# A change to a kernel

A Trainium2 kernel in Tile for eight cores. Each change is traced through the code before it is run; then its result is given, and at the end why.

## The inputs

From the reference program:

~~~python
D_MODEL = 1024
BATCH = 1
SEQ = 1024
DEPTH = 2
DEC_BATCH = 1
DEC_SEQ = 1024
PAST_LEN = 128
N_GROUPS = 4
GROUP_W = D_MODEL // N_GROUPS
HEAD_DIM = 64
CONV_A_W = 3
MLA_HEADS = GROUP_W // HEAD_DIM
MLA_NOPE = 64
MLA_ROPE = 32
MLA_V = GROUP_W // MLA_HEADS
MLA_Q_RANK = 3 * D_MODEL // 16
MLA_KV_RANK = D_MODEL // 8
ROPE_THETA = 10000.0
CONV_C_W = 31
SWA_HEADS = GROUP_W // HEAD_DIM
SWA_KV_HEADS = 2
SWA_G = SWA_HEADS // SWA_KV_HEADS
WINDOW = 128
BLOCK = 128
N_BUCKETS = 32
MAX_DIST = 128
EPS = 1e-6
NEG = -1e30
IN_SIZES = (
    GROUP_W, GROUP_W, GROUP_W, GROUP_W,
    MLA_Q_RANK, MLA_KV_RANK, MLA_ROPE, GROUP_W,
    GROUP_W, GROUP_W, GROUP_W,
    SWA_HEADS * HEAD_DIM, SWA_KV_HEADS * HEAD_DIM,
    SWA_KV_HEADS * HEAD_DIM, GROUP_W,
)
IN_WIDTH = sum(IN_SIZES)
kernel_name = "hybrid_parallel_group_encoder"
_drawn_inputs = setup_float32
def setup_float32(seed: int = 0) -> dict:
    key = jax.random.key(0)
    ks = jax.random.split(key, 20)
    f = jnp.float32
    nrm = lambda k, shape, sc: jax.random.normal(k, shape, f) * sc
    return {
        "x_prompt": jax.random.normal(ks[0], (BATCH, SEQ, D_MODEL), f),
        "x_sample": jax.random.normal(ks[1], (DEC_BATCH, DEC_SEQ, D_MODEL), f),
        "g_pre": 1.0 + nrm(ks[2], (DEPTH, D_MODEL), 0.01),
        "g_post": 1.0 + nrm(ks[3], (DEPTH, D_MODEL), 0.01),
        "w_in": nrm(ks[4], (DEPTH, D_MODEL, IN_WIDTH), D_MODEL ** -0.5),
        "w_out": nrm(ks[5], (DEPTH, N_GROUPS * GROUP_W, D_MODEL), (N_GROUPS * GROUP_W) ** -0.5),
        "conv_a_w": nrm(ks[6], (DEPTH, CONV_A_W, GROUP_W), CONV_A_W ** -0.5),
        "conv_a_b": nrm(ks[7], (DEPTH, GROUP_W), 0.01),
        "mla_g_q": 1.0 + nrm(ks[8], (DEPTH, MLA_Q_RANK), 0.01),
        "mla_w_q_up": nrm(ks[9], (DEPTH, MLA_Q_RANK, MLA_HEADS * (MLA_NOPE + MLA_ROPE)), MLA_Q_RANK ** -0.5),
        "mla_g_kv": 1.0 + nrm(ks[10], (DEPTH, MLA_KV_RANK), 0.01),
        "mla_w_kv_up": nrm(ks[11], (DEPTH, MLA_KV_RANK, MLA_HEADS * (MLA_NOPE + MLA_V)), MLA_KV_RANK ** -0.5),
        "conf_w_dw": nrm(ks[12], (DEPTH, CONV_C_W, GROUP_W), CONV_C_W ** -0.5),
        "conf_b_dw": nrm(ks[13], (DEPTH, GROUP_W), 0.01),
        "conf_ln_g": 1.0 + nrm(ks[14], (DEPTH, GROUP_W), 0.01),
        "conf_ln_b": nrm(ks[15], (DEPTH, GROUP_W), 0.01),
        "conf_w_pw": nrm(ks[16], (DEPTH, GROUP_W, GROUP_W), GROUP_W ** -0.5),
        "swa_sink": nrm(ks[17], (DEPTH, SWA_HEADS), 0.5),
        "rel_bias": nrm(ks[18], (N_BUCKETS, SWA_HEADS), 0.5),
    }
def setup_float32(seed=0):
    import zlib
    import numpy as np
    out = dict(_drawn_inputs(seed))
    spreads = {}
    factors = {'g_post': 5.161,
     'conv_a_b': 5.527,
     'mla_g_q': 8.0,
     'mla_g_kv': 8.0,
     'conf_b_dw': 4.748,
     'conf_ln_g': 7.963,
     'conf_ln_b': 8.0,
     'swa_sink': 64.0}
    for name, (base, spread) in spreads.items():
        noise = np.random.default_rng([zlib.crc32(name.encode()), seed]).standard_normal(out[name].shape)
        drawn = base * np.exp(spread * noise) if base else spread * noise
        out[name] = __import__('jax').numpy.asarray(drawn.astype(out[name].dtype))
    for name, factor in factors.items():
        out[name] = (out[name] * factor).astype(out[name].dtype)
    return out
def setup_inputs():
    return {k: jnp.asarray(v).astype(jnp.bfloat16) for k, v in setup_float32(0).items()}
~~~

## The kernel

This version passes the check below. Parts that the changes do not touch are left out, as marked.

~~~python
import math
import numpy as np
import ml_dtypes
import concourse.bass as bass
from concourse import mybir
from concourse.replica_groups import get_cc_xor_peer_info
dt = mybir.dt
F32, F32R, F16, BF16, I32 = dt.float32, dt.float32r, dt.float16, dt.bfloat16, dt.int32
AF = mybir.ActivationFunctionType
OP = mybir.AluOpType
AX = mybir.AxisListType
GROUPS = [list(range(8))]
D = 1024
NK = 8
EPS = 1e-6
NEG = -1e30
QS = 96.0 ** -0.5
AB, AC, AH, AG = 0, 256, 512, 768
BQ, BG = 1024, 1376
CVA, CVB, CG = 1632, 1888, 2144
DQ, DK, DV, DG = 2400, 2656, 2784, 2912
R_DW, R_DWB, R_LNG, R_LNB, R_CAW, R_CAB = 0, 62, 64, 66, 68, 74
WARM = 84
M_LO, M_KT, M_V, M_UE, M_AE, M_SZ = 256, 512, 768, 1024, 1084, 1088
def input_shard_spec():
    rows = ("core_b", "hbm")
    return {"x_prompt": (None, rows, None), "x_sample": (None, rows, None)}
def _t5_buckets(rel):
    half, max_exact = 16, 8
    n = np.abs(rel)
    large = max_exact + (np.log(np.maximum(n, 1) / max_exact) / math.log(128 / max_exact) * (half - max_exact)).astype(np.int32)
    large = np.minimum(large, half - 1)
    return (rel > 0).astype(np.int32) * half + np.where(n < max_exact, n, large).astype(np.int32)
def _tables():
    inv = (10000.0 ** (-np.arange(0, 32, 2, dtype=np.float32) / 32)).astype(np.float32)
    ang = np.arange(1024, dtype=np.float32)[:, None] * inv[None, :]
    cos, sin = np.cos(ang).astype(np.float32), np.sin(ang).astype(np.float32)
    qt = np.zeros((4, 128, 2, 256), np.float32)
    kt = np.zeros((4, 128, 2, 2, 32), np.float32)
    for b in range(4):
        r = slice(b * 256, b * 256 + 256)
        c2 = np.concatenate([cos[r], cos[r]], 1).T
        s2 = np.concatenate([sin[r], sin[r]], 1).T
        qt[b, :, 0] = np.tile(c2, (4, 1)) * QS
        qt[b, :, 1] = np.tile(s2, (4, 1)) * QS
        for t in range(2):
            rr = slice(b * 256 + t * 128, b * 256 + t * 128 + 128)
            kt[b, :, t, 0] = np.concatenate([cos[rr], cos[rr]], 1)
            kt[b, :, t, 1] = np.concatenate([-sin[rr], sin[rr]], 1)
    mask = np.zeros((8, 128, 4), np.float32)
    for c in range(8):
        left, right = c % 4 != 0, c % 4 != 3
        mask[c, :, 0] = float(left)
        mask[c, :, 1] = float(right)
        mask[c, :, 2] = 0.0 if left else NEG
        mask[c, :, 3] = 0.0 if right else NEG
    rel = np.arange(512) - 255
    oh = np.zeros((33, 512), np.float32)
    oh[_t5_buckets(rel), np.arange(512)] = 1.0
    oh[32] = np.where(np.abs(rel) <= 128, 0.0, NEG)
    ident = np.eye(128, dtype=np.float32)
    return qt, kt, mask, oh.astype(ml_dtypes.bfloat16), ident, ident[::-1].copy().astype(ml_dtypes.bfloat16)
def kernel(tc, ins, outs):
    nc = tc.nc
    V, S, G, T, SP = nc.vector, nc.scalar, nc.gpsimd, nc.tensor, nc.sync
    NOSYNC = mybir.DependencyInfo(mybir.DependencyClass.NoSync, mybir.DependencyReason.DATA)
    first = {}
    def mm(out, lhsT, rhs, bank, start=False, stop=False):
        key = id(bank)
        is_first = key not in first
        i = T.matmul(out, lhsT, rhs, start=is_first, stop=stop, skip_group_check=True)
        if is_first:
            first[key] = (i, bank)
        else:
            tc.add_manual_dep(i.ins, first[key][0].ins.name, NOSYNC, reason="bank start")
        return i
    qt_np, kt_np, mask_np, oh_np, id_np, anti_np = _tables()
    qt_d = nc.inline_tensor(qt_np, name="tqt")
# ... lines 79 to 83 left out
    btab = nc.dram_tensor("btab", [4, 512], BF16)
    spid = SP.partition_id()
    gpid = G.partition_id()
    apid = S.partition_id()
    vpid = V.partition_id()
    stream = vpid // 4
    astream = apid // 4
    base = stream * 4
    sbase = (spid // 4) * 4
    left = (vpid + 7) % 8
    right = (vpid + 1) % 8
    with tc.sbuf_pool(name="c", bufs=1) as cp, tc.sbuf_pool(name="w", bufs=1) as wp, \
            tc.sbuf_pool(name="r", bufs=2) as rp, tc.psum_pool(name="ps", bufs=3) as pp:
        def bank(tag="p"):
            return pp.tile([128, 512], F32, name="b" + tag, tag=tag, bufs={"p": 3, "s": 3, "o": 2}[tag])
        wcols = {}
        def load_w(l, name, lo, n, eng):
            if n == 256:
                t = wp.tile([128, NK, n], BF16, name="wcol", tag="wcol", bufs=5)
            else:
                t = wp.tile([128, NK, n], BF16, name="w_" + name)
            eng.dma_start(t[:], ins["w_in"][l, :, lo:lo + n].rearrange("(k p) n -> p k n", p=128))
            wcols[name] = t
        GROUPS_W = [("B", BQ, 352), ("Dkv", DK, 256), ("Cvb", CVB, 256), ("Cva", CVA, 256), ("Ah", AH, 256), ("Ac", AC, 256),
                    ("Dq", DQ, 256), ("Ag", AG, 256), ("Ab", AB, 256), ("Dg", DG, 256), ("Cg", CG, 256), ("Bg", BG, 256)]
        order = tc.manual_schedule(engines={mybir.EngineType.SP, mybir.EngineType.Activation, mybir.EngineType.Pool})
        order.__enter__()
        xr = cp.tile([128, 2, D], F32, name="xr")
        xx = rp.tile([128, 2, 2, D], BF16, name="xx", tag="gather", bufs=1)
        idf = cp.tile([128, 128], F32, name="idf")
        stA = cp.tile([4, 256], BF16, name="stA")
        stB = rp.tile([76, 256], BF16, name="stB", tag="cv", bufs=1)
        msk = cp.tile([128, 4], F32, name="msk")
        ktab = cp.tile([128, 2, 2, 32], F32, name="ktab")
        qtab = cp.tile([128, 2, 256], F32, name="qtab")
        gpre = wp.tile([128, D], BF16, name="gpre")
        V.memset(stA[:], 0.0)
        SP.dma_start(xx[:, 0, 0], ins["x_prompt"][0, 0:128])
        S.dma_start(xx[:, 1, 0], ins["x_sample"][0, 0:128])
        SP.dma_start(gpre[:], ins["g_pre"][0:1, :].broadcast_to([128, D]))
        S.dma_start(idf[:], id_d[:, :])
        G.dma_start(msk[:], mask_d[bass.ds(gpid, 1)].rearrange("o p c -> p (o c)"))
        G.dma_start(stA[0:2, 0:192], ins["mla_g_q"][:, :])
        G.dma_start(stA[2:4, 0:128], ins["mla_g_kv"][:, :])
        load_w(0, "B", BQ, 352, SP)
        SP.dma_start(xx[:, 0, 1], ins["x_prompt"][0, 128:256])
        S.dma_start(xx[:, 1, 1], ins["x_sample"][0, 128:256])
        load_w(0, *GROUPS_W[1], SP)
        b4 = spid % 4
        SP.dma_start(ktab[:], kt_d[bass.ds(b4, 1)].rearrange("o p t c d -> p (o t) c d"))
        onesb = cp.tile([128, 128], BF16, name="onesb")
        V.memset(onesb[:], 1.0)
        wb = bank("o")
        for i in range(WARM):
            mm(wb[:, 0:128], onesb[:], onesb[:], wb)
        onesc = cp.tile([128, 128], BF16, name="onesc")
        V.memset(onesc[:], 1.0 / 256)
        mhalf = cp.tile([128, 8], F32, name="mhalf")
        V.memset(mhalf[:], -0.5)
        act0 = cp.tile([128, 1], F32, name="act0")
        S.activation(act0[:], mhalf[:, 0:1], AF.Tanh)
        order.__exit__(None, None, None)
        ss = [rp.tile([128, 2], F32, name="ss") for t in range(2)]
        ssv = []
        for t in range(2):
            xa = xx[:, bass.ds(astream, 1), t, 0:512].rearrange("p o d -> p (o d)")
            xv = xx[:, bass.ds(stream, 1), t, 512:1024].rearrange("p o d -> p (o d)")
            junk = rp.tile([128, 512], BF16, name="junk", tag="th")
            S.activation(junk[:], xa, AF.Square, scale=1.0 / 32, accum_out=ss[t][:, 0:1])
            jv = rp.tile([128, 512], BF16, name="jv", tag="tm")
            V.tensor_tensor_reduce(jv[:], xv, xv, 1.0 / 1024, EPS, OP.mult, OP.add, ss[t][:, 1:2])
            v = rp.tile([128, 1], F32, name="ssv")
            V.tensor_tensor(v[:], ss[t][:, 0:1], ss[t][:, 1:2], OP.add)
            ssv.append(v)
            V.tensor_copy(xr[:, t], xx[:, bass.ds(stream, 1), t].rearrange("p o d -> p (o d)"))
        idb = cp.tile([128, 128], BF16, name="idb")
        PA = cp.tile([128, 2, 4], F32, name="PA")
        idr = cp.tile([128, 128], F32R, name="idr")
        id16 = cp.tile([128, 128], F16, name="id16")
        msg = cp.tile([128, M_SZ], F16, name="msg")
        kTx = cp.tile([128, 512], F16, name="kTx")
        vpd = cp.tile([128, 4, 2, 192], F16, name="vpd")
        qpad = cp.tile([128, 4, 256], F16, name="qpad")
        ux = cp.tile([128, 2, 286], F16, name="ux")
        wx = cp.tile([128, 2, 258], F32, name="wx")
        Kt = cp.tile([128, 4, 1024], F32R, name="Kt")
        Qt = cp.tile([128, 4, 256], F32R, name="Qt")
        Qn = cp.tile([96, 4, 256], F32R, name="Qn")
        Vt = cp.tile([128, 8, 4, 128], F16, name="Vt")
        mz = cp.tile([128, 2, 4, 32], F32R, name="mz")
        PT = cp.tile([128, 2, 76], F32, name="PT")
        PW = cp.tile([128, 2, 62], BF16, name="PW")
        PTh = cp.tile([128, 2, 76], F32, name="PTh")
        sinkb = cp.tile([128, 8], BF16, name="sinkb")
        rb = cp.tile([33, 4], BF16, name="rb")
        oh = rp.tile([33, 512], BF16, name="oh", tag="a1p", bufs=1)
        bsb = rp.tile([4, 512], BF16, name="bsb", tag="a2p", bufs=1)
        anti = rp.tile([128, 128], BF16, name="anti", tag="zh")
        bias = cp.tile([128, 2, 4, 384], BF16, name="bias")
        hank = wp.tile([128, 4, 384], BF16, name="hank", tag="wout")
        sinks = cp.tile([128, 2, 2, 4], F32, name="sinks")
        def late_setup():
            V.tensor_copy(idb[:], idf[:])
            b = bank()
# ... lines 188 to 193 left out
            V.tensor_copy(PT[:].rearrange("p c r -> p (c r)"), b[:, 0:152])
            V.tensor_scalar(PTh[:], PT[:], 0.5, None, OP.mult)
            V.tensor_copy(PW[:], PTh[:, :, 0:62])
            V.tensor_copy(idr[:], idf[:])
# ... lines 198 to 201 left out
            S.dma_start(btab[:, :], bsb[:])
            S.dma_start(hank[:], bass.AP(btab, 0, [[1, 128], [512, 4], [1, 384]]))
            for t in range(2):
                V.tensor_copy(sinks[:, :, t, :], sinkb[:].rearrange("p (l h) -> p l h", l=2))
        def bias_setup():
            for h in range(4):
                tb = bank()
                mm(tb[:, 0:384], anti[:], hank[:, h], tb)
                S.copy(bias[:, 0, h], tb[:, 0:384])
                V.tensor_copy(bias[:, 1, h], bias[:, 0, h])
            V.tensor_scalar(bias[:, 0, :, 0:128], bias[:, 0, :, 0:128], msk[:, 2:3], None, OP.add)
            V.tensor_scalar(bias[:, 1, :, 256:384], bias[:, 1, :, 256:384], msk[:, 3:4], None, OP.add)
        def pow_half(v, n, name):
            o = rp.tile([128, n], F32, name=name)
            i = G.tensor_tensor(o[:], v, mhalf[:, 0:n], OP.pow)
            return o, i
        rpow = [None]
        def rms_pow(sums, name):
            v = rp.tile([128, 1], F32, name=name + "_v")
            G.tensor_scalar(v[:], sums[:, 0:1], sums[:, 1:2], EPS, OP.add, OP.add)
            return pow_half(v[:], 1, name)
        def rms_newton(sums, name):
            v = rp.tile([128, 1], F32, name=name + "_v")
            y = rp.tile([128, 1], F32, name=name)
            z = rp.tile([128, 1], F32, name=name + "_z")
            V.tensor_scalar(v[:], sums[:, 0:1], sums[:, 1:2], EPS, OP.add, OP.add)
            V.tensor_scalar(z[:].bitcast(I32), v[:].bitcast(I32), 1, None, OP.logical_shift_right)
            V.tensor_scalar(y[:].bitcast(I32), z[:].bitcast(I32), -1, 0x5f3759df, OP.mult, OP.add)
            for _ in range(3):
                V.scalar_tensor_tensor(z[:], y[:], y[:], v[:], OP.mult, OP.mult)
                V.tensor_scalar(z[:], z[:], -0.5, 1.5, OP.mult, OP.add)
                V.tensor_tensor(y[:], y[:], z[:], OP.mult)
            return y
        def tr(out, src, b):
            key = id(b)
            i = T.transpose(out, src, idf[:])
            if key not in first:
                first[key] = (i, b)
            return i
        def new_h():
            return (rp.tile([128, NK, 256], F16, name="hT", bufs=1),
                    rp.tile([128, NK, 256], F16, name="hL", tag="hL", bufs=1))
        def xT(t, hT, hL, g):
            ts = slice(t * 128, (t + 1) * 128)
            if g is gpre:
                rstd, rpow[0] = pow_half(ssv[t][:], 1, "rstd")
            else:
                rstd, rpow[0] = rms_pow(ss[t], "rstd")
            xn = xns[:, t]
            for kq in range(2):
                hs = slice(kq * 512, kq * 512 + 512)
                V.scalar_tensor_tensor(xn[:, hs], xr[:, t, hs], rstd[:], g[:, hs], OP.mult, OP.mult)
                b = bank("o")
                for j in range(4):
                    k = kq * 4 + j
                    tr(b[:, j * 128:(j + 1) * 128], xn[:, k * 128:(k + 1) * 128], b)
                bv = b[:].rearrange("p (j q) -> p j q", j=4)
                S.copy(hT[:, kq * 4:kq * 4 + 4, ts], bv)
                V.tensor_tensor(hL[:, kq * 4:kq * 4 + 4, ts], bv, hT[:, kq * 4:kq * 4 + 4, ts], OP.subtract)
        for l in range(2):
            spo = tc.manual_schedule(engines={mybir.EngineType.SP})
            spo.__enter__()
            for nme, lo, n in GROUPS_W[2 if l == 0 else 0:6]:
                load_w(l, nme, lo, n, SP)
            qu = wp.tile([128, 2, 384], BF16, name="qu")
            SP.dma_start(qu[:, 0], ins["mla_w_q_up"][l, 0:128])
            SP.dma_start(qu[0:64, 1], ins["mla_w_q_up"][l, 128:192])
            SP.dma_start(qu[64:128, 1], ins["mla_w_q_up"][l, 128:192])
            kvu = wp.tile([128, 512], BF16, name="kvu")
            if l == 0:
                SP.dma_start(rb[0:32], ins["rel_bias"][:, :])
                SP.dma_start(oh[:], oh_d[:, :])
                SP.dma_start(sinkb[:], ins["swa_sink"][:, :].rearrange("l h -> (l h)").unsqueeze(0).broadcast_to([128, 8]))
                SP.dma_start(qtab[:], qt_d[bass.ds(b4, 1)].rearrange("o p c q -> p (o c) q"))
                SP.dma_start(anti[:], anti_d[:, :])
                V.memset(rb[32:33], 1.0)
            SP.dma_start(kvu[:], ins["mla_w_kv_up"][l])
            for nme, lo, n in GROUPS_W[6:]:
                load_w(l, nme, lo, n, SP)
            if l == 0:
                gnext = wp.tile([128, D], BF16, name="gpre")
                SP.dma_start(gnext[:], ins["g_pre"][1:2, :].broadcast_to([128, D]))
            wpw = wp.tile([128, 2, 256], BF16, name="wpw")
            SP.dma_start(wpw[:], ins["conf_w_pw"][l].rearrange("(k p) n -> p k n", p=128))
            gpost = wp.tile([128, D], BF16, name="gpost")
            SP.dma_start(gpost[:], ins["g_post"][l:l + 1, :].broadcast_to([128, D]))
            spo.__exit__(None, None, None)
            W = dict(wcols)
            if l == 0:
                hT, hL = new_h()
                xns = rp.tile([128, 2, D], F32, name="xns", tag="Gk", bufs=1)
                for t in range(2):
                    xT(t, hT, hL, gpre)
                with tc.issue_after(rpow[0].ins):
                    G.dma_start(stB[R_DW:R_DW + 62], ins["conf_w_dw"][:, :, :].rearrange("l k c -> (l k) c"))
                    G.dma_start(stB[R_DWB:R_DWB + 2], ins["conf_b_dw"][:, :])
# ... lines 298 to 304 left out
            qA = rp.tile([128, 2, 256], F16, name="qA", bufs=1)
            qB = rp.tile([128, 256], F16, name="qB", bufs=1)
            krm = rp.tile([96, 256], F32, name="krm", bufs=1)
# ... lines 308 to 311 left out
            def lat(t):
                ts = slice(t * 128, (t + 1) * 128)
                b = bank("s")
                for k in range(NK):
                    mm(b[:, 0:352], hT[:, k, ts], W["B"][:, k], b)
                for k in range(NK):
                    mm(b[:, 0:352], hL[:, k, ts], W["B"][:, k], b)
                s2 = rp.tile([128, 2], F32, name="s2")
                jk = rp.tile([128, 192], F16, name="jk")
                S.activation(jk[:], b[:, 0:192], AF.Square, scale=192.0 ** -0.5, accum_out=s2[:, 0:1])
                S.activation(jk[:, 0:128], b[:, 192:320], AF.Square, scale=128.0 ** -0.5, accum_out=s2[:, 1:2])
                v2 = rp.tile([128, 2], F32, name="v2")
                G.tensor_scalar(v2[:], s2[:], 1.0, EPS, OP.mult, OP.add)
                r2, r2pow = pow_half(v2[:], 2, "r2")
                nb = rp.tile([128, 352], F32, name="nb", tag="tm")
                ra = rp.tile([128, 32], F32, name="ra")
                rb2 = rp.tile([128, 32], F32, name="rb2")
                V.tensor_tensor(ra[:], b[:, 320:352], ktab[:, t, 0], OP.mult)
                V.tensor_tensor(rb2[:, 0:16], b[:, 336:352], ktab[:, t, 1, 0:16], OP.mult)
                V.tensor_tensor(rb2[:, 16:32], b[:, 320:336], ktab[:, t, 1, 16:32], OP.mult)
                V.tensor_tensor(nb[:, 192:224], ra[:], rb2[:], OP.add)
                V.tensor_scalar(nb[:, 0:192], b[:, 0:192], r2[:, 0:1], None, OP.mult)
                S.activation(nb[:, 224:352], b[:, 192:320], AF.Copy, scale=r2[:, 1:2])
                nbs[t] = nb
                return r2pow
            def proj2(w, b):
                for c in range(2):
                    for k in range(NK):
                        mm(b[:, c * 256:(c + 1) * 256], w[:, k, c * 128:(c + 1) * 128], hT[:, k], b)
            def dkv(t, b):
                for k in range(NK):
                    mm(b[:, t * 128:(t + 1) * 128], W["Dkv"][:, k, 0:128], hT[:, k, t * 128:(t + 1) * 128], b)
                for k in range(NK):
                    mm(b[:, 256 + t * 128:384 + t * 128], hT[:, k, t * 128:(t + 1) * 128], W["Dkv"][:, k, 128:256], b)
            def projt(w, t, b):
                for c in range(2):
                    for k in range(NK):
                        mm(b[:, c * 256 + t * 128:c * 256 + (t + 1) * 128], w[:, k, c * 128:(c + 1) * 128], hT[:, k, t * 128:(t + 1) * 128], b)
# ... lines 350 to 355 left out
            if l == 0:
                with tc.issue_after(r2pow.ins):
                    for h in range(4):
                        G.memset(Kt[96:97, h].bitcast(F32), 1.0)
# ... lines 360 to 370 left out
            for t in range(2):
                ts = slice(t * 128, (t + 1) * 128)
                nb = nbs[t]
                tb = bank("s")
# ... lines 375 to 384 left out
            th = rp.tile([128, 512], F16, name="th", tag="th")
            S.activation(th[:], bvb[:], AF.Tanh, scale=0.5)
            b = bva
            V.scalar_tensor_tensor(ux[:, :, 15:271], th[:].rearrange("p (c q) -> p c q", c=2), 1.0, b[:].rearrange("p (c q) -> p c q", c=2), OP.add, OP.mult)
            uev = msg[:, M_UE:M_UE + 60].rearrange("p (c e) -> p c e", c=2)
            V.tensor_copy(uev[:, :, 0:15], ux[:, :, 15:30])
# ... lines 391 to 393 left out
            ahs = rp.tile([128, 512], F32, name="ahs", tag="tm")
# ... lines 395 to 401 left out
            Gt = rp.tile([128, 8, M_SZ], F16, name="Gt", tag="gather", bufs=1)
            Gk = rp.tile([96, 8, 256], F32, name="Gk", tag="Gk", bufs=1)
            with tc.collective(replica_groups=GROUPS, shared_outs=[Gt[:], Gk[64:96]], sems=1) as cc:
                (recv,) = cc.sems
                cc.remote_dma_broadcast_einops(Gk[64:96], krm[64:96], remote_sem=recv, repeat="R p f -> S p R f")
                cc.remote_dma_broadcast_einops(Gt[:], msg[:], remote_sem=recv, repeat="R p f -> S p R f")
                trig = cc.last_trigger
                cc.wait_inc(recv, 32, acquire=[Gt[:], Gk[64:96]])
            dg = wp.tile([128, 2, 31, 128], BF16, name="dg", tag="dg")
            def diag(eng, c, k0, k1):
                n = k1 - k0
                eng.tensor_tensor(dg[:, c, k0:k1], idb[:].unsqueeze(1).broadcast_to([128, n, 128]),
                                  PW[:, c, l * 31 + k0:l * 31 + k1].unsqueeze(2).broadcast_to([128, n, 128]), OP.mult)
            diag(V, 0, 0, 16)
# ... lines 416 to 421 left out
            def gate(name):
                b = bank()
                proj2(W[name], b)
                th = rp.tile([128, 512], F16, name="th", tag="th")
                S.activation(th[:], b[:], AF.Tanh, scale=0.5)
                g = rp.tile([128, 512], F16, name="g_" + name, bufs=1)
                V.scalar_tensor_tensor(g[:], th[:], 1.0, b[:], OP.add, OP.mult)
                gates[name] = g
            def qproj(out, lhs, b):
                mm(out, lhs(0), qA[:, 0], b)
                mm(out, lhs(0), qA[:, 1], b)
                mm(out, lhs(1), qB[:], b)
            qsw = wp.tile([128, 2, 4, 32], BF16, name="qsw")
            qu4 = qu[:].rearrange("p k (h c) -> p k h c", h=4)
            qun = wp.tile([128, 2, 4, 64], BF16, name="qun")
            qur = wp.tile([128, 2, 4, 32], BF16, name="qur")
            kvn = wp.tile([128, 4, 64], BF16, name="kvn")
# ... lines 439 to 454 left out
            rq1 = rp.tile([128, 256], F32, name="rq1", tag="tm")
            rq2 = rp.tile([128, 256], F32, name="rq2", tag="tm")
# ... lines 457 to 471 left out
            abg = rp.tile([128, 512], F16, name="abg", bufs=1)
# ... lines 473 to 480 left out
            kvs = rp.tile([128, 4, 512], F16, name="kvs", tag="hL", bufs=1)
# ... lines 482 to 486 left out
            wout = wp.tile([128, NK, D], BF16, name="wout", tag="wout")
# ... lines 488 to 494 left out
            for c in range(2):
                a1 = rp.tile([128, 256], F32, name="a1", tag="a1p", bufs=1)
                a2 = rp.tile([128, 256], F32, name="a2", tag="a2p", bufs=1)
                w3 = [PT[:, c, R_CAW + l * 3 + k:R_CAW + l * 3 + k + 1] for k in range(3)]
                G.tensor_scalar(a1[:], wx[:, c, 0:256], w3[0], PT[:, c, R_CAB + l:R_CAB + l + 1], OP.mult, OP.add)
                for k in (1, 2):
                    G.tensor_scalar(a2[:], wx[:, c, k:k + 256], w3[k], 1.0, OP.mult, OP.mult)
                    G.tensor_tensor(a1[:], a1[:], a2[:], OP.add)
                G.tensor_tensor(ya[:, c * 256:(c + 1) * 256], a1[:], abg[:, c * 256:(c + 1) * 256], OP.mult)
            m8 = rp.tile([128, 2, 4], F32, name="m8")
            n8 = rp.tile([128, 2, 4], F32, name="n8")
            s8 = rp.tile([128, 2, 4], F32, name="s8")
            e8 = rp.tile([128, 2, 4], F32, name="e8")
            r8 = rp.tile([128, 2, 4], F32, name="r8")
            Ps = {}
            def swa_scores(t):
                for h in range(4):
                    b = bank()
                    mm(b[:, 0:384], qpad[:, h, t * 128:(t + 1) * 128], kTx[:, t * 128:t * 128 + 384], b)
                    Sb = rp.tile([128, 384], F32, name="Sb", bufs=2)
                    V.tensor_tensor_reduce(Sb[:], b[:, 0:384], bias[:, t, h], 1.0, sinks[:, l, t, h:h + 1], OP.add, OP.max, m8[:, t, h:h + 1])
                    G.tensor_scalar(n8[:, t, h:h + 1], m8[:, t, h:h + 1], -1.0, 0.0, OP.mult, OP.add)
                    P = rp.tile([128, 384], F16, name="Pw", bufs=8)
                    S.activation(P[:], Sb[:], AF.Exp, bias=n8[:, t, h:h + 1], accum_out=s8[:, t, h:h + 1])
                    Ps[t, h] = P
                G.tensor_tensor(e8[:, t], sinks[:, l, t], n8[:, t], OP.add)
                S.activation(e8[:, t], e8[:, t], AF.Exp)
                G.tensor_tensor(r8[:, t], s8[:, t], e8[:, t], OP.add)
                V.reciprocal(r8[:, t], r8[:, t])
            kvu4 = kvu[:].rearrange("p (h c) -> p h c", h=4)
            def keys(p):
                for half in range(2):
                    b = bank("s")
                    for s in range(2):
                        for part in range(2):
                            mm(b[:, s * 256:(s + 1) * 256], kvn[:, 2 * p:2 * p + 2].rearrange("p h c -> p (h c)"), kvs[:, half * 2 + s, part * 256:(part + 1) * 256], b)
                    hs = slice(half * 512, half * 512 + 512)
                    (V.tensor_copy if p == 0 else S.copy)(Kt[0:64, 2 * p, hs], b[0:64])
                    S.copy(Kt[0:64, 2 * p + 1, hs], b[64:128])
            mp = rp.tile([128, 2, 4], F32, name="mp")
            def maxima(h):
                for t in range(2):
                    ts = slice(t * 128, (t + 1) * 128)
                    bd, b0 = bank("p"), bank("s")
                    mm(bd[:], Qt[0:96, h, ts], Kt[0:96, h, 512:1024], bd)
                    mm(bd[:], Qn[0:96, h, ts], Kt[0:96, h, 0:512], bd)
                    mm(b0[:], Qt[0:96, h, ts], Kt[0:96, h, 0:512], b0)
                    rl = rp.tile([128, 512], F32, name="rl", tag="tm")
                    S.activation(rl[:], bd[:], AF.Relu)
                    jx = rp.tile([128, 512], BF16, name="jx", tag="th")
                    V.tensor_tensor_reduce(jx[:], b0[:], rl[:], 1.0, -3.0e38, OP.add, OP.max, mp[:, t, h:h + 1])
            def values(s):
                b = bank("s")
                for i in range(2):
                    mm(b[:, i * 256:(i + 1) * 256], kvs[:, s, i * 128:(i + 1) * 128], kvu4[:, :, 64:128], b)
                bv = b[:].rearrange("p (i g e c) -> p i g e c", i=2, g=2, e=2)
                Vv = Vt[:, 2 * s:2 * s + 2].rearrange("p i (g e) c -> p i g e c", e=2)
                S.copy(Vv[:, :, :, 0, 0:64], bv[:, :, :, 0])
                S.copy(Vv[:, :, :, 1, 64:128], bv[:, :, :, 1])
# ... lines 554 to 561 left out
            for s in range(4):
                values(s)
            V.tensor_scalar(mz[:, :, :, 0], mp[:], -1.0, None, OP.mult)
            b = bank("s")
            for t in range(2):
                mm(b[:, t * 128:(t + 1) * 128], mz[:, t].rearrange("p h c -> p (h c)"), idr[:], b)
            for h in range(4):
                (S.copy if h % 2 else V.tensor_copy)(Qt[96:97, h], b[32 * h:32 * h + 1, 0:256])
            cv = rp.tile([128, 2, 256], F16, name="cv", tag="cv", bufs=1)
            cb = bank("o")
            for c in range(2):
                for k in range(31):
                    mm(cb[:, c * 256:(c + 1) * 256], dg[:, c, k], ux[:, c, k:k + 256], cb)
            for c in range(2):
                S.activation(cv[:, c], cb[:, c * 256:(c + 1) * 256], AF.Identity, bias=PT[:, c, R_DWB + l:R_DWB + l + 1])
            yd = gates["Dg"]
            ydp = bank("o")
            for t in range(2):
                for h in range(4):
                    dr = rp.tile([128, 128], F16, name="dr", bufs=4)
# ... lines 582 to 585 left out
                    PTd = rp.tile([128, 384], F16, name="PTd", bufs=2)
                    (S.copy if h % 2 else V.tensor_copy)(PTd[:], b[:, 0:384])
                    g = h // 2
                    lo = 64 if h % 2 == 0 else 0
                    for k in range(3):
                        mm(ydp[:, g * 256 + t * 128:g * 256 + (t + 1) * 128], vpd[:, t + k, g, lo:lo + 128], PTd[:, k * 128:(k + 1) * 128], ydp)
# ... lines 592 to 595 left out
            xc = rp.tile([128, 2, 256], F16, name="xc", bufs=1)
            V.tensor_tensor(xc[:], cv[:], mb[:, 0:256].unsqueeze(1).broadcast_to([128, 2, 256]), OP.subtract)
            sq = rp.tile([128, 2, 256], F16, name="sq", tag="th")
# ... lines 599 to 602 left out
            lv = rp.tile([128, 2], F32, name="lv")
            V.tensor_scalar(lv[:], mb[:, 256:258], EPS, None, OP.add)
            lr, _ = pow_half(lv[:], 2, "lr")
            rbk = bank()
            for t in range(2):
                dl = rp.tile([128, 128], F16, name="dl")
                V.tensor_scalar(dl[:], id16[:], lr[:, t:t + 1], None, OP.mult)
                mm(rbk[:, t * 128:(t + 1) * 128], onesb[:], dl[:], rbk)
            V.tensor_tensor(xc[:], xc[:], rbk[:, 0:256].unsqueeze(1).broadcast_to([128, 2, 256]), OP.mult)
            zt = rp.tile([128, 2, 256], F16, name="zt", tag="cv", bufs=1)
            for c in range(2):
                gi, bi = R_LNG + l, R_LNB + l
                zh = rp.tile([128, 256], F16, name="zh", tag="zh")
                S.activation(zh[:], xc[:, c], AF.Tanh, scale=PTh[:, c, gi:gi + 1], bias=PTh[:, c, bi:bi + 1])
                za = rp.tile([128, 256], F16, name="za")
                V.tensor_scalar(za[:], xc[:, c], PT[:, c, gi:gi + 1], PT[:, c, bi:bi + 1], OP.mult, OP.add)
                V.scalar_tensor_tensor(zt[:, c], zh[:], 1.0, za[:], OP.add, OP.mult)
            b = bank()
            for c in range(2):
# ... lines 622 to 627 left out
            def ybfin(p, t):
                O = Os[p]
                sm = rp.tile([128, 128], F32, name="sm")
                rc = rp.tile([128, 128], F32, name="rc")
                cs = slice(p * 256 + t * 128, p * 256 + (t + 1) * 128)
                oe, oo = slice(t * 128, (t + 1) * 128), slice(256 + t * 128, 256 + (t + 1) * 128)
                S.copy(sm[0:64], O[64:128, oe])
                S.copy(sm[64:128], O[0:64, oo])
                V.reciprocal(rc[:], sm[:])
                V.scalar_tensor_tensor(rc[:], rc[:], 0.5, gates["Bg"][:, cs], OP.mult, OP.mult)
                V.tensor_tensor(yb[0:64, cs], O[0:64, oe], rc[0:64], OP.mult)
                V.tensor_tensor(yb[64:128, cs], O[64:128, oo], rc[64:128], OP.mult)
            for p in range(2):
                O = bank("o")
                for e in range(2):
                    h = 2 * p + e
                    for kk in range(4):
# ... lines 645 to 648 left out
                        P = rp.tile([128, 512], F16, name="Pm", bufs=3)
# ... lines 650 to 659 left out
            if l == 1:
                xo2 = rp.tile([128, 2, D], BF16, name="xo", tag="hL", bufs=1)
            bks = {}
            for t in range(2):
                for half in range(2):
                    bks[t, half] = bank("p" if t == 0 else "s")
            def wo(t, lst):
                for half in range(2):
                    b = bks[t, half]
                    for (k, y, c) in lst:
                        i = mm(b[:], y[:, c * 256 + t * 128:c * 256 + (t + 1) * 128], wout[:, k, half * 512:(half + 1) * 512], b)
                return i
            ss_next = []
            def post(t):
                sp = rp.tile([128, 2], F32, name="spost")
                tms = []
                for half in range(2):
                    hs = slice(half * 512, (half + 1) * 512)
                    b = bks[t, half]
                    jp = rp.tile([128, 512], F16, name="jp", tag="th")
                    S.activation(jp[:], b[:], AF.Square, scale=1.0 / 32, accum_out=sp[:, half:half + 1])
                    tm = rp.tile([128, 512], F32, name="tm", tag="tm", bufs=2)
                    V.tensor_tensor(tm[:], b[:], gpost[:, hs], OP.mult)
                    tms.append(tm)
                if l == 1 and t == 1:
                    ro, pi = rms_newton(sp, "ron"), None
                else:
                    ro, pi = rms_pow(sp, "ro")
                sst = rp.tile([128, 2], F32, name="ss")
                ss_next.append(sst)
                for half in range(2):
                    hs = slice(half * 512, (half + 1) * 512)
                    V.scalar_tensor_tensor(xr[:, t, hs] if l == 0 else xo2[:, t, hs], tms[half][:], ro[:], xr[:, t, hs], OP.mult, OP.add)
                    if l == 0:
                        jn = rp.tile([128, 512], F16, name="jn", tag="th")
                        S.activation(jn[:], xr[:, t, hs], AF.Square, scale=1.0 / 32, accum_out=sst[:, half:half + 1])
                return pi
            wo(0, early)
            ybfin(1, 0)
            w0 = wo(0, last)
            powi = post(0)
            ybfin(1, 1)
            with tc.issue_after(w0.ins):
                wo(1, early)
                wo(1, last)
            if l == 0:
                ss = ss_next
                hT, hL = new_h()
                xns = rp.tile([128, 2, D], F32, name="xns", tag="Gk", bufs=1)
                xT(0, hT, hL, gnext)
                post(1)
                xT(1, hT, hL, gnext)
            else:
                post(1)
        Go = [(rp if t == 0 else wp).tile([128, 8, D], BF16, name="Go", tag="gather" if t == 0 else "dg", bufs=1) for t in range(2)]
        with tc.issue_after(powi.ins):
            with tc.collective(replica_groups=GROUPS, shared_outs=[Go[0][:], Go[1][:]], sems=4) as cc:
                for arm in tc.SwitchCoreId([mybir.EngineType.Pool], n=512):
                    rank = arm.logical % 8
                    if rank == 0:
                        cc.wait_entry_barrier(synchronizes=[])
                        for t in range(2):
                            cc.wait_inc(cc.sems[t], 3 * 16, acquire=[Go[t][:, 1:4]])
                            cc.wait_inc(cc.sems[2 + t], 4 * 8, acquire=[Go[t][:, 4:8]])
                    else:
                        peer = get_cc_xor_peer_info(arm.logical, rank, node_id_4=arm.node_id_4)
                        assert peer.peer_dma_mask.bit_count() == (16 if rank < 4 else 8)
                        for t in range(2):
                            cc.remote_dma(Go[t][:, rank], xo2[:, t], remote_sem=cc.sems[t if rank < 4 else 2 + t], pid=peer.peer_pid,
                                          routing_id=peer.peer_routing_id, dma_engine_mask=peer.peer_dma_mask)
        first_core = 1 - (spid + 7) // 8
        first_core_a = 1 - (apid + 7) // 8
        oo = [[outs[s][0].rearrange("(c t p) d -> t p c d", t=2, p=128)[t] for t in range(2)] for s in range(2)]
        tail = tc.manual_schedule(engines={mybir.EngineType.SP, mybir.EngineType.Activation})
        tail.__enter__()
        for t in range(2):
            SP.dma_start(oo[0][t][:, 0:1], xo2[:, t:t + 1], cond=first_core)
        for t in range(2):
            SP.dma_start(oo[0][t][:, 1:4], Go[t][:, 1:4], cond=first_core)
            S.dma_start(oo[1][t], Go[t][:, 4:8], cond=first_core_a)
        tail.__exit__(None, None, None)
~~~

## The check

Each version is built for the chip and then run in the instruction-level simulator with its race detector on. The run must end, and the outputs must be finite and agree with the reference within bounds. A version can fail by a data race, a semaphore race, a deadlock, NaN or inf, wrong values, a read of memory that it has not written, or a refusal by the build. The simulator fills memory that was never written with NaN and refuses most reads of bytes that still belong to an earlier tile. Tile gives a tile its slot at its first write; tiles of one tag take their slots in the order in which the code first writes them, while other ready work may be reordered; a deadlock over slots is found when the kernel is built.

## Change 1, to the kernel above

~~~diff
--- before.py
+++ after.py
@@ -109,7 +109,7 @@
         order = tc.manual_schedule(engines={mybir.EngineType.SP, mybir.EngineType.Activation, mybir.EngineType.Pool})
         order.__enter__()
         xr = cp.tile([128, 2, D], F32, name="xr")
-        xx = rp.tile([128, 2, 2, D], BF16, name="xx", tag="gather", bufs=1)
+        xx = [rp.tile([128, 2, D], BF16, name="xx", tag="gather" if t == 0 else "hL", bufs=1) for t in range(2)]
         idf = cp.tile([128, 128], F32, name="idf")
         stA = cp.tile([4, 256], BF16, name="stA")
         stB = rp.tile([76, 256], BF16, name="stB", tag="cv", bufs=1)
@@ -118,16 +118,16 @@
         qtab = cp.tile([128, 2, 256], F32, name="qtab")
         gpre = wp.tile([128, D], BF16, name="gpre")
         V.memset(stA[:], 0.0)
-        SP.dma_start(xx[:, 0, 0], ins["x_prompt"][0, 0:128])
-        S.dma_start(xx[:, 1, 0], ins["x_sample"][0, 0:128])
+        SP.dma_start(xx[0][:, 0], ins["x_prompt"][0, 0:128])
+        S.dma_start(xx[0][:, 1], ins["x_sample"][0, 0:128])
         SP.dma_start(gpre[:], ins["g_pre"][0:1, :].broadcast_to([128, D]))
         S.dma_start(idf[:], id_d[:, :])
         G.dma_start(msk[:], mask_d[bass.ds(gpid, 1)].rearrange("o p c -> p (o c)"))
         G.dma_start(stA[0:2, 0:192], ins["mla_g_q"][:, :])
         G.dma_start(stA[2:4, 0:128], ins["mla_g_kv"][:, :])
         load_w(0, "B", BQ, 352, SP)
-        SP.dma_start(xx[:, 0, 1], ins["x_prompt"][0, 128:256])
-        S.dma_start(xx[:, 1, 1], ins["x_sample"][0, 128:256])
+        SP.dma_start(xx[1][:, 0], ins["x_prompt"][0, 128:256])
+        S.dma_start(xx[1][:, 1], ins["x_sample"][0, 128:256])
         load_w(0, *GROUPS_W[1], SP)
         b4 = spid % 4
         SP.dma_start(ktab[:], kt_d[bass.ds(b4, 1)].rearrange("o p t c d -> p (o t) c d"))
@@ -146,8 +146,8 @@
         ss = [rp.tile([128, 2], F32, name="ss") for t in range(2)]
         ssv = []
         for t in range(2):
-            xa = xx[:, bass.ds(astream, 1), t, 0:512].rearrange("p o d -> p (o d)")
-            xv = xx[:, bass.ds(stream, 1), t, 512:1024].rearrange("p o d -> p (o d)")
+            xa = xx[t][:, bass.ds(astream, 1), 0:512].rearrange("p o d -> p (o d)")
+            xv = xx[t][:, bass.ds(stream, 1), 512:1024].rearrange("p o d -> p (o d)")
             junk = rp.tile([128, 512], BF16, name="junk", tag="th")
             S.activation(junk[:], xa, AF.Square, scale=1.0 / 32, accum_out=ss[t][:, 0:1])
             jv = rp.tile([128, 512], BF16, name="jv", tag="tm")
@@ -155,7 +155,7 @@
             v = rp.tile([128, 1], F32, name="ssv")
             V.tensor_tensor(v[:], ss[t][:, 0:1], ss[t][:, 1:2], OP.add)
             ssv.append(v)
-            V.tensor_copy(xr[:, t], xx[:, bass.ds(stream, 1), t].rearrange("p o d -> p (o d)"))
+            V.tensor_copy(xr[:, t], xx[t][:, bass.ds(stream, 1)].rearrange("p o d -> p (o d)"))
         idb = cp.tile([128, 128], BF16, name="idb")
         PA = cp.tile([128, 2, 4], F32, name="PA")
         idr = cp.tile([128, 128], F32R, name="idr")
@@ -220,18 +220,6 @@
             v = rp.tile([128, 1], F32, name=name + "_v")
             G.tensor_scalar(v[:], sums[:, 0:1], sums[:, 1:2], EPS, OP.add, OP.add)
             return pow_half(v[:], 1, name)
-        def rms_newton(sums, name):
-            v = rp.tile([128, 1], F32, name=name + "_v")
-            y = rp.tile([128, 1], F32, name=name)
-            z = rp.tile([128, 1], F32, name=name + "_z")
-            V.tensor_scalar(v[:], sums[:, 0:1], sums[:, 1:2], EPS, OP.add, OP.add)
-            V.tensor_scalar(z[:].bitcast(I32), v[:].bitcast(I32), 1, None, OP.logical_shift_right)
-            V.tensor_scalar(y[:].bitcast(I32), z[:].bitcast(I32), -1, 0x5f3759df, OP.mult, OP.add)
-            for _ in range(3):
-                V.scalar_tensor_tensor(z[:], y[:], y[:], v[:], OP.mult, OP.mult)
-                V.tensor_scalar(z[:], z[:], -0.5, 1.5, OP.mult, OP.add)
-                V.tensor_tensor(y[:], y[:], z[:], OP.mult)
-            return y
         def tr(out, src, b):
             key = id(b)
             i = T.transpose(out, src, idf[:])
@@ -670,7 +658,7 @@
                         i = mm(b[:], y[:, c * 256 + t * 128:c * 256 + (t + 1) * 128], wout[:, k, half * 512:(half + 1) * 512], b)
                 return i
             ss_next = []
-            def post(t):
+            def post(t, finish=None):
                 sp = rp.tile([128, 2], F32, name="spost")
                 tms = []
                 for half in range(2):
@@ -681,10 +669,7 @@
                     tm = rp.tile([128, 512], F32, name="tm", tag="tm", bufs=2)
                     V.tensor_tensor(tm[:], b[:], gpost[:, hs], OP.mult)
                     tms.append(tm)
-                if l == 1 and t == 1:
-                    ro, pi = rms_newton(sp, "ron"), None
-                else:
-                    ro, pi = rms_pow(sp, "ro")
+                ro, pi = rms_pow(sp, "ro") if finish is None else finish(sp)
                 sst = rp.tile([128, 2], F32, name="ss")
                 ss_next.append(sst)
                 for half in range(2):
@@ -694,6 +679,31 @@
                         jn = rp.tile([128, 512], F16, name="jn", tag="th")
                         S.activation(jn[:], xr[:, t, hs], AF.Square, scale=1.0 / 32, accum_out=sst[:, half:half + 1])
                 return pi
+            Go = []
+            def gather(sp):
+                v = rp.tile([128, 1], F32, name="ro_v")
+                V.tensor_scalar(v[:], sp[:, 0:1], sp[:, 1:2], EPS, OP.add, OP.add)
+                o = rp.tile([128, 1], F32, name="rol")
+                Go.extend((rp if t == 0 else wp).tile([128, 8, D], BF16, name="Go", tag="gather" if t == 0 else "dg", bufs=1) for t in range(2))
+                with tc.issue_after(powi.ins):
+                    with tc.collective(replica_groups=GROUPS, shared_outs=[Go[0][:], Go[1][:]], sems=4) as cc:
+                        for arm in tc.SwitchCoreId([mybir.EngineType.Pool], n=512):
+                            rank = arm.logical % 8
+                            if rank == 0:
+                                G.tensor_tensor(o[:], v[:], mhalf[:, 0:1], OP.pow)
+                                cc.wait_entry_barrier(synchronizes=[])
+                                for t in range(2):
+                                    cc.wait_inc(cc.sems[t], 3 * 16, acquire=[Go[t][:, 1:4]])
+                                    cc.wait_inc(cc.sems[2 + t], 4 * 8, acquire=[Go[t][:, 4:8]])
+                            else:
+                                peer = get_cc_xor_peer_info(arm.logical, rank, node_id_4=arm.node_id_4)
+                                assert peer.peer_dma_mask.bit_count() == (16 if rank < 4 else 8)
+                                for t in range(2):
+                                    cc.remote_dma(Go[t][:, rank], xo2[:, t], remote_sem=cc.sems[t if rank < 4 else 2 + t], pid=peer.peer_pid,
+                                                  routing_id=peer.peer_routing_id, dma_engine_mask=peer.peer_dma_mask)
+                                    if t == 0:
+                                        G.tensor_tensor(o[:], v[:], mhalf[:, 0:1], OP.pow)
+                return o, None
             wo(0, early)
             ybfin(1, 0)
             w0 = wo(0, last)
@@ -710,23 +720,7 @@
                 post(1)
                 xT(1, hT, hL, gnext)
             else:
-                post(1)
-        Go = [(rp if t == 0 else wp).tile([128, 8, D], BF16, name="Go", tag="gather" if t == 0 else "dg", bufs=1) for t in range(2)]
-        with tc.issue_after(powi.ins):
-            with tc.collective(replica_groups=GROUPS, shared_outs=[Go[0][:], Go[1][:]], sems=4) as cc:
-                for arm in tc.SwitchCoreId([mybir.EngineType.Pool], n=512):
-                    rank = arm.logical % 8
-                    if rank == 0:
-                        cc.wait_entry_barrier(synchronizes=[])
-                        for t in range(2):
-                            cc.wait_inc(cc.sems[t], 3 * 16, acquire=[Go[t][:, 1:4]])
-                            cc.wait_inc(cc.sems[2 + t], 4 * 8, acquire=[Go[t][:, 4:8]])
-                    else:
-                        peer = get_cc_xor_peer_info(arm.logical, rank, node_id_4=arm.node_id_4)
-                        assert peer.peer_dma_mask.bit_count() == (16 if rank < 4 else 8)
-                        for t in range(2):
-                            cc.remote_dma(Go[t][:, rank], xo2[:, t], remote_sem=cc.sems[t if rank < 4 else 2 + t], pid=peer.peer_pid,
-                                          routing_id=peer.peer_routing_id, dma_engine_mask=peer.peer_dma_mask)
+                post(1, gather)
         first_core = 1 - (spid + 7) // 8
         first_core_a = 1 - (apid + 7) // 8
         oo = [[outs[s][0].rearrange("(c t p) d -> t p c d", t=2, p=128)[t] for t in range(2)] for s in range(2)]
~~~

### Trace

1. Hunks in order.
 - a. `xx` goes from one `[128, 2, 2, D]` BF16 tile (tag "gather") to two `[128, 2, D]` tiles, tags "gather" and "hL".
 - b. Four input DMAs are re-indexed to `xx[t][:, s]`.
 - c. `xa`, `xv` and the `xr` copy are re-indexed.
 - d. `rms_newton` is removed.
 - e. `post(t, finish=None)` takes its rstd from `finish(sp)` when one is given.
 - f. New `gather(sp)` holds `v`, `o` (tag "rol"), both `Go` tiles and the final collective. A Pool `pow` sits inside each arm.
 - g. Layer 1 calls `post(1, gather)`, and the collective after the loop is gone.

2. Hunks a to c, indices. The old tile was indexed [stream, t] and the new one is `xx[t]` with [stream]. For t = 0, `x_prompt[0, 0:128]` goes to `xx[0][:, 0]` and `x_sample[0, 0:128]` to `xx[0][:, 1]`. For t = 1, rows 128:256 go to `xx[1][:, 0]` and `xx[1][:, 1]`. The read `xx[t][:, bass.ds(astream, 1), 0:512]` has shape [128, 1, 512], which "p o d -> p (o d)" flattens to [128, 512]. The copy to `xr[:, t]` gives [128, 1024]. Every byte read is written by a DMA of the same name and index.

3. Hunk a, slots. Each `xx` tile takes 2·1024·2 = 4096 B per partition. Tag "hL" already holds `hL` at 8·256·2 = 4096 B, `kvs` at 4·512·2 = 4096 B and `xo2` at 2·1024·2 = 4096 B, so the slot does not grow. Tag "gather" is sized by `Gt`, 8·1088·2 = 17408 B, so it does not shrink. Does the single "hL" slot form a cycle? Its next owner, `hL`, is first written in `xT(0)`, by `V.tensor_tensor(hL[...])`. The readers of `xx[1]` are the Square on ScalarE, the `tensor_tensor_reduce` on VectorE and the `xr[:, 1]` copy. They need only the DMAs and the "th"/"tm" scratch slots, never `hL`. The release comes without help from its successor, and the question closes at those three readers.

4. Hunk d. The only call to `rms_newton` was in the `l == 1 and t == 1` branch, which hunk e removes. No name is left dangling.

5. Hunks e and f, names. `powi = post(0)` runs before `post(1, gather)`, so the closure finds `powi`. `Go = []` is rebound in each layer, and the layer 1 list is filled by `Go.extend(...)` before `Go[0][:]` is used. The tail reads that same list. The loop variable `t` inside `gather` is local, so the `t = 1` of `post` is untouched. `xo2` exists in layer 1.

6. Hunk f, operands. `v` is fp32 [128, 1] in SBUF, written by VectorE from `sp`, whose two columns are the accumulator outputs of the ScalarE Squares. `G.tensor_tensor(o[:], v[:], mhalf[:, 0:1], OP.pow)` reads SBUF only, and Pool needs no PSUM access. `mhalf` is set at the start. In the rank 0 arm `o` is written once. In ranks 1 to 7 it is written once, under `if t == 0`. So `o` is written on every core.

7. Hunk f, order inside `post(1, gather)` in layer 1. The text order is:
 - Squares of both halves into `sp`, and products into `tms`;
 - `ro, pi = rms_pow(sp, "ro") if finish is None else finish(sp)`, which runs the whole of `gather`;
 - then `V.scalar_tensor_tensor(... xo2[:, t, hs], tms[half][:], ro[:], xr[:, t, hs], ...)` for both halves with t = 1.

 Inside `gather`, rank 1 issues `cc.remote_dma(Go[0][:, 1], xo2[:, 0], ...)`, then `pow` into `o`, then `cc.remote_dma(Go[1][:, 1], xo2[:, 1], ...)`. Ranks 4 and 7 follow the same pattern with `Go[1][:, 4]` and `Go[1][:, 7]`. Who has written `xo2[:, 1]` by the second send?

8. Candidate writers of `xo2[:, 1]`. `post(0)` writes `xo2[:, 0, 0:512]` and `xo2[:, 0, 512:1024]` only. `post(1)` writes `xo2[:, 1, ...]`, but after `finish(sp)` has returned. No other printed line of layer 1 writes `xo2`, and the call sequence from `wo(0, early)` to `post(1, gather)` is printed in full. The send of `xo2[:, 1]` therefore precedes its only writer in the code.

9. Could the dependency tracker still place the write first? Dependencies are taken from the access history as instructions are traced. The send is traced first, so the later VectorE write receives a write-after-read edge and must follow the send. The value of that write also hangs on `o`, which is produced inside the same Switch. A true edge from write to send would have to leave the arm between its `pow` and its second send. Nothing in the printed arm expresses such a wait: between them stands only the loop's next trip. The placement of `pow` suggests an intended overlap of rstd with the first send, but the data of the second send is two VectorE instructions past that `pow`.

10. What the send finds. `xo2` takes the "hL" slot at its first write, in `post(0)`. Its second half, bytes 2048 to 4095 per partition of the slot, was last written as `kvs[:, 2:4]`, since `kvs` is 4 × 512 × 2 B. Under the name `xo2` those bytes have not been written. The simulator refuses most reads of bytes that still belong to an earlier tile. Seven of the eight cores perform this read, for every possible schedule. If such a read were let through, core 0 would receive compressed-KV numbers in `Go[1]` and store them as output rows.

11. Remaining places, hazards. The later write of `xo2[:, 1]` against the send's read is the edge named in step 9, so it is tracked and adds no earlier fault. Rank 0 does not send, and its tail DMA `SP.dma_start(oo[0][t][:, 0:1], xo2[:, t:t + 1], ...)` comes after `post` and reads finished bytes for both t.

12. Remaining places, semaphores. Sends from ranks 1 to 3 add 3·16 = 48 to `cc.sems[t]`, and ranks 4 to 7 add 4·8 = 32 to `cc.sems[2 + t]`. The waits are `3 * 16` and `4 * 8`, unchanged. Does rank 0 hang with its `pow` before `cc.wait_entry_barrier`? The `pow` needs `v`, which needs `sp`, made from layer 1's `bks` banks and not from `Go`. VectorE writes `v` before the collective starts, so no cycle follows from printed lines.

13. Remaining places, slots of `Go`. `Go[0]` takes "gather", and its previous owner `Gt` is consumed earlier in layer 1 (some of those readers lie in omitted lines). `Go[1]` takes "dg" after the convolution's `dg` reads. Both allocations match the previous version and only move ahead of the last two `xo2` writes, which touch neither tag.

14. Weighing. The `xx` split, the name changes, the new `pow` operands and the semaphore counts close. The send of `xo2[:, 1]` before its writer does not close. It holds on every schedule and is met at the send itself, before any output comparison could report wrong values. The forecast is a refused read of bytes still belonging to the previous "hL" tile. A lesser possibility is that it appears as a build complaint or as wrong rows.

Verdict before the run: it reads memory that it has not written, or goes out of bounds (chance of passing: 5 in 100).

### Result

The version read memory that it had not written, or went out of bounds.

~~~text
concourse.bass_interp.WorkerFailure: Worker process crashed during simulation: 2 (exit code 1), 3 (exit code 1), 8 (exit code 1)
Worker 2 raised RuntimeError: Attempt to read data for sbuf tensor xo_2543 (id: 381) accessed memory that's potentially conflicting with
- kvs_1989 (line 469, id: 289)
(The other workers' errors are in this exception's `raised`, and on stderr.)
~~~

## Trying a fix

Steps 7 to 10 found this fault: `xo_2543` (id 381) is the source `xo2[:, 1]` of the second send, and `kvs_1989` (id 289) is the earlier "hL" tile. The repair must write those rows inside each arm, between `pow` and that send.

~~~diff
--- before.py
+++ after.py
@@ -670,5 +670,7 @@
                     V.tensor_tensor(tm[:], b[:], gpost[:, hs], OP.mult)
                     tms.append(tm)
-                ro, pi = rms_pow(sp, "ro") if finish is None else finish(sp)
+                if finish is not None:
+                    return finish(sp, tms)
+                ro, pi = rms_pow(sp, "ro")
                 sst = rp.tile([128, 2], F32, name="ss")
                 ss_next.append(sst)
@@ -681,8 +683,14 @@
                 return pi
             Go = []
-            def gather(sp):
+            def gather(sp, tms):
                 v = rp.tile([128, 1], F32, name="ro_v")
                 V.tensor_scalar(v[:], sp[:, 0:1], sp[:, 1:2], EPS, OP.add, OP.add)
                 o = rp.tile([128, 1], F32, name="rol")
+                def rows():
+                    G.tensor_tensor(o[:], v[:], mhalf[:, 0:1], OP.pow)
+                    for half in range(2):
+                        hs = slice(half * 512, (half + 1) * 512)
+                        G.tensor_scalar(tms[half][:], tms[half][:], o[:], 1.0, OP.mult, OP.mult)
+                        G.tensor_tensor(xo2[:, 1, hs], tms[half][:], xr[:, 1, hs], OP.add)
                 Go.extend((rp if t == 0 else wp).tile([128, 8, D], BF16, name="Go", tag="gather" if t == 0 else "dg", bufs=1) for t in range(2))
                 with tc.issue_after(powi.ins):
@@ -691,5 +699,5 @@
                             rank = arm.logical % 8
                             if rank == 0:
-                                G.tensor_tensor(o[:], v[:], mhalf[:, 0:1], OP.pow)
+                                rows()
                                 cc.wait_entry_barrier(synchronizes=[])
                                 for t in range(2):
@@ -703,6 +711,6 @@
                                                   routing_id=peer.peer_routing_id, dma_engine_mask=peer.peer_dma_mask)
                                     if t == 0:
-                                        G.tensor_tensor(o[:], v[:], mhalf[:, 0:1], OP.pow)
-                return o, None
+                                        rows()
+                return None
             wo(0, early)
             ybfin(1, 0)
~~~

Each arm now writes both halves of `xo2[:, 1]` on Pool after `pow`, and ranks 1 to 7 do so before the second send, so that send gains a true dependency. Rank 0 writes them before its tail store. The operands are all in SBUF, and counts and slots are unchanged. The new risk is that exclusive arms write a DMA source: a dependency carried from one arm to another could refuse the build or race. That seems less likely than a pass. Chance of passing: 77 in 100.

The patched version passed the check.

The run confirms that the version with the writes on Pool in every arm passes; the patched version was not run on a chip. It cures the fault: the second send gains a producer and still follows the first. It gives up VectorE's fused step for two Pool instructions per half. "must write those rows inside each arm" is too strong: rank 0 has no send, and writes before the Switch would also serve, without the overlap.

## Why change 1 failed

Tile takes dependencies from the access history in the order in which the code is traced: a send waits only for writes traced before it, and a write traced afterwards must follow the send. The rule that decides the case, that most reads of bytes still belonging to an earlier tile are refused, is the check's. The starting kernel was protected because all of `post(1)` was traced before its collective.

On hardware the outputs would be wrong: the code makes seven cores send old `kvs` bytes, and core 0 stores `Go[1]` in the outputs (not run).

The trace in hindsight. The forecast was right, and by the real cause. Steps 7 and 8 decided it, and step 10 named the `kvs` bytes correctly. The writes of `kvs` are left out, so that attribution leaned on the slot order until the message confirmed it.

Step 3, "They need only the DMAs and the "th"/"tm" scratch slots", is false: the Square and the reduce also need an `ss` slot for `ss[t]`, which two buffers supply. Step 12, "VectorE writes `v` before the collective starts", is not established as an execution order: the printed lines show only that it is traced earlier, and the first send of ranks 1 to 7 does not need `v`. What protects `o` is that the `pow` reads `v`.

Step 13's earlier `Gt` readers are partly left out; the patched version passed with both `Go` tiles in the same slots. The failing run settles step 9's doubt: no hidden edge placed the write first. No second fault showed.

To carry over. When a send, or any other instruction that reads a buffer, is moved earlier in the code, check that every write whose value it must read is traced before it, since a write traced afterwards only becomes a write-after-read.
